# PE warm-up matmuls at kernel start, and small input DMAs held back behind the first x and conv work

A Trainium2 kernel in Tile, reviewed for correctness before it was run.

## The reference

~~~python
import math
import jax, jax.numpy as jnp
from jax import lax
import numpy as np
D_MODEL = 1024
BATCH = 1
SEQ = 512
DEPTH = 1
D_MIX = D_MODEL
D_CONV = D_MIX // 2
CONV_WIDTH = 3
N_ATT_HEADS = 4
ATT_VDIM = (D_MIX - D_CONV) // N_ATT_HEADS
ATT_QKDIM = ATT_VDIM // 2
D_QK = N_ATT_HEADS * 2 * ATT_QKDIM
D_V = N_ATT_HEADS * ATT_VDIM
D_IN_PROJ = 3 * D_CONV + 2 * D_QK + D_V
Q_BLOCK = 128
PEER_HEADS = 8
PEER_NKEYS = 128
PEER_NEXPERTS = PEER_NKEYS * PEER_NKEYS
PEER_TOPK = 16
PEER_DQ = 256
PEER_DHALF = PEER_DQ // 2
PEER_CHUNK = 128
LN_EPS = 1e-5
DEEPNORM_ALPHA = (2 * DEPTH) ** 0.25
DEEPNORM_BETA = (8 * DEPTH) ** -0.25
kernel_name = "hymba_conv_diffattn_peer_deepnorm"
def layer_norm(x, g, b):
    xf = x.astype(jnp.float32)
    mu = jnp.mean(xf, axis=-1, keepdims=True)
    var = jnp.mean(jnp.square(xf - mu), axis=-1, keepdims=True)
    y = (xf - mu) * lax.rsqrt(var + LN_EPS) * g.astype(jnp.float32) + b.astype(jnp.float32)
    return y.astype(x.dtype)
def rms_norm(x, g):
    xf = x.astype(jnp.float32)
    y = xf * lax.rsqrt(jnp.mean(jnp.square(xf), axis=-1, keepdims=True) + LN_EPS) * g.astype(jnp.float32)
    return y.astype(x.dtype)
def short_conv(h, w, b):
    s = h.shape[1]
    hp = jnp.pad(h, ((0, 0), (CONV_WIDTH - 1, 0), (0, 0)))
    y = b + w[CONV_WIDTH - 1] * h
    for j in range(CONV_WIDTH - 1):
        y = y + w[j] * hp[:, j:j + s]
    return y
def diff_attention(q, k, v, lam):
    b, s, h, _, d = q.shape
    nblk = s // Q_BLOCK
    scale = 1.0 / math.sqrt(d)
    qb = q.reshape(b, nblk, Q_BLOCK, h, 2, d).transpose(1, 0, 2, 3, 4, 5)
    kpos = jnp.arange(s)
    def one_block(args):
        i, qi = args
        sc = jnp.einsum('bqhpd,bkhpd->bhpqk', qi, k).astype(jnp.float32) * scale
        qpos = i * Q_BLOCK + jnp.arange(Q_BLOCK)
        mask = kpos[None, :] <= qpos[:, None]
        sc = jnp.where(mask, sc, -jnp.inf)
        p = jax.nn.softmax(sc, axis=-1)
        a = p[:, :, 0] - lam * p[:, :, 1]
        return jnp.einsum('bhqk,bkhd->bqhd', a.astype(v.dtype), v)
    out = lax.map(one_block, (jnp.arange(nblk), qb))
    return out.transpose(1, 0, 2, 3, 4).reshape(b, s, h, v.shape[-1])
def peer(x, wq, keys, u, v):
    b, s, d = x.shape
    t = b * s
    xt = x.reshape(t // PEER_CHUNK, PEER_CHUNK, d)
    def one_chunk(xc):
        q = (xc @ wq).reshape(PEER_CHUNK, PEER_HEADS, 2, PEER_DHALF)
        sc = jnp.einsum('chpd,hpnd->chpn', q, keys).astype(jnp.float32)
        s1, i1 = lax.top_k(sc[:, :, 0], PEER_TOPK)
        s2, i2 = lax.top_k(sc[:, :, 1], PEER_TOPK)
        cand = (s1[..., :, None] + s2[..., None, :]).reshape(PEER_CHUNK, PEER_HEADS, PEER_TOPK * PEER_TOPK)
        cidx = (i1[..., :, None] * PEER_NKEYS + i2[..., None, :]).reshape(PEER_CHUNK, PEER_HEADS, PEER_TOPK * PEER_TOPK)
        top_s, pos = lax.top_k(cand, PEER_TOPK)
        eidx = jnp.take_along_axis(cidx, pos, axis=-1)
        g = jax.nn.softmax(top_s, axis=-1).astype(xc.dtype)
        ue = u[eidx]
        act = jax.nn.gelu(jnp.einsum('chkd,cd->chk', ue, xc), approximate=False)
        ve = v[eidx]
        return jnp.einsum('chk,chkd->cd', g * act, ve)
    return lax.map(one_chunk, xt).reshape(b, s, d)
def setup_inputs(seed: int = 0) -> dict:
    key = jax.random.key(seed)
    ks = jax.random.split(key, 20)
    f32 = jnp.float32
    L, D = DEPTH, D_MODEL
    nrm = lambda k, shp: jax.random.normal(k, shp, f32)
    return {
        "x": nrm(ks[0], (BATCH, SEQ, D)),
        "w_in": nrm(ks[1], (L, D, D_IN_PROJ)) * D ** -0.5,
        "conv_w": nrm(ks[2], (L, CONV_WIDTH, D_CONV)) * CONV_WIDTH ** -0.5,
        "conv_b": nrm(ks[3], (L, D_CONV)) * 0.01,
        "lam_q1": nrm(ks[4], (L, ATT_QKDIM)) * 0.1,
        "lam_k1": nrm(ks[5], (L, ATT_QKDIM)) * 0.1,
        "lam_q2": nrm(ks[6], (L, ATT_QKDIM)) * 0.1,
        "lam_k2": nrm(ks[7], (L, ATT_QKDIM)) * 0.1,
        "subln_g": 1.0 + 0.01 * nrm(ks[8], (L, ATT_VDIM)),
        "w_out": nrm(ks[9], (L, D_MIX, D)) * D_MIX ** -0.5 * DEEPNORM_BETA,
        "ln1_g": 1.0 + 0.01 * nrm(ks[10], (L, D)),
        "ln1_b": 0.01 * nrm(ks[11], (L, D)),
        "peer_wq": nrm(ks[12], (L, D, PEER_HEADS * PEER_DQ)) * D ** -0.5,
        "peer_keys": nrm(ks[13], (L, PEER_HEADS, 2, PEER_NKEYS, PEER_DHALF)) * PEER_DHALF ** -0.5,
        "peer_u": nrm(ks[14], (L, PEER_NEXPERTS, D)) * D ** -0.5,
        "peer_v": nrm(ks[15], (L, PEER_NEXPERTS, D)) * DEEPNORM_BETA * PEER_HEADS ** -0.5,
        "ln2_g": 1.0 + 0.01 * nrm(ks[16], (L, D)),
        "ln2_b": 0.01 * nrm(ks[17], (L, D)),
    }
def reference(x, w_in, conv_w, conv_b, lam_q1, lam_k1, lam_q2, lam_k2, subln_g, w_out,
              ln1_g, ln1_b, peer_wq, peer_keys, peer_u, peer_v, ln2_g, ln2_b):
    b, s, _ = x.shape
    splits = [D_CONV, 2 * D_CONV, 3 * D_CONV, 3 * D_CONV + D_QK, 3 * D_CONV + 2 * D_QK]
    for l in range(DEPTH):
        proj = x @ w_in[l]
        gb, gc, hc, q, k, v = jnp.split(proj, splits, axis=-1)
        y_conv = gb * short_conv(gc * hc, conv_w[l], conv_b[l])
        lam_init = 0.8 - 0.6 * math.exp(-0.3 * l)
        lam = (jnp.exp(jnp.sum(lam_q1[l].astype(jnp.float32) * lam_k1[l].astype(jnp.float32)))
               - jnp.exp(jnp.sum(lam_q2[l].astype(jnp.float32) * lam_k2[l].astype(jnp.float32)))
               + lam_init)
        q = q.reshape(b, s, N_ATT_HEADS, 2, ATT_QKDIM)
        k = k.reshape(b, s, N_ATT_HEADS, 2, ATT_QKDIM)
        v = v.reshape(b, s, N_ATT_HEADS, ATT_VDIM)
        y_att = diff_attention(q, k, v, lam)
        y_att = rms_norm(y_att, subln_g[l]) * (1.0 - lam_init)
        y_mix = jnp.concatenate([y_conv, y_att.reshape(b, s, D_V)], axis=-1) @ w_out[l]
        x = layer_norm(DEEPNORM_ALPHA * x + y_mix, ln1_g[l], ln1_b[l])
        y_ffn = peer(x, peer_wq[l], peer_keys[l], peer_u[l], peer_v[l])
        x = layer_norm(DEEPNORM_ALPHA * x + y_ffn, ln2_g[l], ln2_b[l])
    return x
_drawn_inputs = setup_inputs
def setup_inputs(seed=0):
    import zlib
    import numpy as np
    out = dict(_drawn_inputs(seed))
    spreads = {}
    factors = {'conv_b': 101.33,
     'lam_k1': 4.734,
     'lam_q2': 5.042,
     'subln_g': 110.128,
     'ln1_g': 60.443,
     'ln1_b': 57.437,
     'ln2_g': 187.931,
     'ln2_b': 188.107}
    for name, (base, spread) in spreads.items():
        noise = np.random.default_rng([zlib.crc32(name.encode()), seed]).standard_normal(out[name].shape)
        drawn = base * np.exp(spread * noise) if base else spread * noise
        out[name] = __import__('jax').numpy.asarray(drawn.astype(out[name].dtype))
    for name, factor in factors.items():
        out[name] = (out[name] * factor).astype(out[name].dtype)
    return out
~~~

## The kernel before

This version passed the check below.

~~~python
from contextlib import ExitStack
import numpy as np
import concourse.bass as bass
import concourse.tile as tile
from concourse import mybir
from concourse.masks import make_identity, make_causal_mask
F32 = mybir.dt.float32
F32R = mybir.dt.float32r
F16 = mybir.dt.float16
BF16 = mybir.dt.bfloat16
U32 = mybir.dt.uint32
AF = mybir.ActivationFunctionType
ALU = mybir.AluOpType
AX = mybir.AxisListType
PSUM = bass.MemoryType.PSUM
DRAM = bass.MemoryType.DRAM
S, D = 512, 1024
NK = 8
NCH = 4
NH = 4
PH = 8
ALPHA = 2.0 ** 0.25
LAM_INIT = 0.2
EPS = 1e-5
ND = 384
NDC = 3
GCH = 3
TG = 16
PACE = 2.4
U_RATE = 0.74
PACED = mybir.DependencyInfo(mybir.DependencyClass.Sync, mybir.DependencyReason.SCHED_ONLY)
NTG = ND // TG
NT = 128
HS_BUFS = 42
NPOOL = 14
TAIL = 4
VR = 3
WB = 4
GA = 4
TK = ((0, 3), (3, 10), (10, 14))
GI2 = 8
GP = 3
GSCALE = 16384.0
def bcast(ap_row, n):
    return bass.AP(tensor=ap_row.tensor, offset=ap_row.offset, ap=[[0, 128], [1, n]])
def build(nc, tc, I, out, dbg=None):
    ctx = ExitStack()
    dbg = dbg or {}
    def load_pool(name, **kw):
        return tc.tile_pool(name=name, **kw)
    const = ctx.enter_context(load_pool("const", bufs=1, side="left"))
    ws = ctx.enter_context(load_pool("wstream", bufs=2, side="left"))
    keep = ctx.enter_context(load_pool("keep", bufs=1, side="left"))
    dram = ctx.enter_context(tc.tile_pool(name="dram", bufs=1, space=DRAM))
    psH = ctx.enter_context(tc.tile_pool(name="psH", bufs=2, space=PSUM))
    G_D = dram.tile([NTG, 128, NT + 8, TG], F32, name="G_D")
    SC_D = [dram.tile([128, 16, 128], F32, name=f"SC_D{j}") for j in range(2)]
    X1_D = dram.tile([NDC, 128, D], F32, name="X1_D")
    def split(raw, hi, lo, sub):
        nc.scalar.copy(out=hi, in_=raw)
        return sub.tensor_sub(lo, raw, hi.bitcast(F32))
    def wblock(src, sub, pool=ws):
        raw = pool.tile([128, 8, 128], F32, name="raw", bufs=3)
        hi = pool.tile([128, 8, 128], F32R, name="whi")
        lo = pool.tile([128, 8, 128], F32R, name="wlo")
        nc.sync.dma_start(out=raw.rearrange("p a b -> p (a b)"), in_=src)
        split(raw, hi, lo, sub)
        return hi, lo
    def mm3(ps, lh, ll, rh, rl, first, last):
        nc.tensor.matmul(ps, lh, rh, start=first, stop=False)
        nc.tensor.matmul(ps, lh, rl, start=False, stop=False)
        return nc.tensor.matmul(ps, ll, rh, start=False, stop=last)
    w0 = wblock(I["w_in"][12], nc.vector)
    xh = keep.tile([128, NK, S], F32R, name="xTh", tag="xTh")
    xl = keep.tile([128, NK, S], F32R, name="xTl", tag="xTl")
    with load_pool("xraw", bufs=4, side="left") as xp:
        for j in range(4):
            raw = xp.tile([128, 2, S], F32, name="xr")
            nc.sync.dma_start(out=raw, in_=I["xT"][:, 2 * j:2 * j + 2, :])
            split(raw, xh[:, 2 * j:2 * j + 2, :], xl[:, 2 * j:2 * j + 2, :], nc.vector)
    ident = const.tile([128, 128], F32, name="ident")
    make_identity(nc, ident)
    identb = const.tile([128, 128], BF16, name="identb")
    nc.vector.tensor_copy(identb, ident)
    cmask = const.tile([128, 128], BF16, name="cmask")
    make_causal_mask(nc, cmask, -1e30)
    cw = const.tile([128, 4, 3], F32, name="cw")
    nc.scalar.dma_start(out=cw, in_=I["conv_w"])
    cb = const.tile([128, 4], F32, name="cb")
    nc.scalar.dma_start(out=cb, in_=I["conv_b"])
    sg = const.tile([128, 1], F32, name="sg")
    nc.scalar.dma_start(out=sg, in_=I["subln_g"])
    nc.vector.tensor_scalar(sg, sg, 1.0 - LAM_INIT, None, op0=ALU.mult)
    lv = const.tile([128, 4, 64], F32, name="lv")
    for i, n in enumerate(("lam_q1", "lam_k1", "lam_q2", "lam_k2")):
        nc.scalar.dma_start(out=lv[:, i, :], in_=bcast(I[n], 64))
    lj = const.tile([128, 64], F32, name="lj")
    ls = const.tile([128, 2], F32, name="ls")
    for i in range(2):
        nc.vector.scalar_tensor_tensor(lj, lv[:, 2 * i, :], 1.0, lv[:, 2 * i + 1, :],
                                       op0=ALU.mult, op1=ALU.mult, accum_out=ls[:, i:i + 1])
    le = const.tile([128, 2], F32, name="le")
    nc.scalar.activation(le, ls, AF.Exp)
    nlam = const.tile([128, 1], F32, name="nlam")
    nc.vector.tensor_sub(nlam, le[:, 1:2], le[:, 0:1])
    nc.vector.tensor_scalar(nlam, nlam, -LAM_INIT, None, op0=ALU.add)
    x1 = keep.tile([128, D], F32, name="x1")
    def rsqrt_eps(o, i, scale, pool, n=1):
        a = pool.tile([128, n], F32, name="rsq_a", bufs=2)
        t = pool.tile([128, n], F32, name="rsq_t", bufs=2)
        nc.vector.tensor_scalar(a, i, scale, EPS, op0=ALU.mult, op1=ALU.add)
        nc.vector.reciprocal(o, a)
        nc.scalar.activation(o, o, AF.Sqrt)
        nc.vector.tensor_mul(t, o, o)
        nc.vector.scalar_tensor_tensor(t, t, -0.5, a, op0=ALU.mult, op1=ALU.mult)
        nc.vector.scalar_tensor_tensor(o, t, 1.5, o, op0=ALU.add, op1=ALU.mult)
    def layernorm(xr, tot, gb, pool, junk):
        nm = pool.tile([128, 1], F32, name="lnnm", bufs=2)
        nc.vector.tensor_scalar(nm, tot, -1.0 / D, None, op0=ALU.mult)
        ss = pool.tile([128, 1], F32, name="lnss", bufs=2)
        nc.scalar.activation(junk, xr, AF.Square, bias=nm, accum_out=ss)
        nc.vector.scalar_tensor_tensor(xr, xr, nm, gb[0], op0=ALU.add, op1=ALU.mult)
        rs = pool.tile([128, 1], F32, name="lnrs", bufs=2)
        rsqrt_eps(rs, ss, 1.0 / D, pool)
        nc.vector.scalar_tensor_tensor(xr, xr, rs, gb[1], op0=ALU.mult, op1=ALU.add)
    psT_ctx = ExitStack()
    psT = psT_ctx.enter_context(tc.tile_pool(name="psT", bufs=2, space=PSUM))
    psS_ctx = ExitStack()
    psS = psS_ctx.enter_context(tc.tile_pool(name="psS", bufs=2, space=PSUM))
    mix_ctx = ExitStack()
    mix = mix_ctx.enter_context(load_pool("mix", bufs=1, side="right"))
    wk = mix_ctx.enter_context(load_pool("wqtmp", bufs=2, side="right"))
    att_ctx = ExitStack()
    att = att_ctx.enter_context(load_pool("att", bufs=2, side="right"))
    ych = mix.tile([128, NK, S], F32R, name="ych")
    ycl = mix.tile([128, NK, S], F32R, name="ycl")
    lnb = mix.tile([128, 2, D], F32, name="ln1gb")
    qz = att.tile([128, NH, 2, S], F32, name="qz", bufs=1)
    kT = att.tile([128, NH, S], F32, name="kT", bufs=1)
    vS = att.tile([128, NCH, NH, 128], F32, name="vS", bufs=1)
    nc.gpsimd.memset(qz[64:128, :, 0, :], 0.0)
    nc.gpsimd.memset(qz[0:64, :, 1, :], 0.0)
    nc.scalar.dma_start(out=lnb[:, 0, :], in_=bcast(I["ln1_g"], D))
    nc.scalar.dma_start(out=lnb[:, 1, :], in_=bcast(I["ln1_b"], D))
    def proj(blk):
        hi, lo = w0 if blk == 12 else wblock(I["w_in"][blk], nc.vector)
        ps = psH.tile([128, S], F32, name="psH")
        for k in range(NK):
            mm3(ps, hi[:, k, :], lo[:, k, :], xh[:, k, :], xl[:, k, :], k == 0, k == NK - 1)
        return ps
    def attention(h, c, yr):
        w = (c + 1) * 128
        qs = slice(c * 128, w)
        sp = psS.tile([128, 2, S], F32, name="psS")
        for p in range(2):
            nc.tensor.matmul(sp[:, p, 0:w], qz[:, h, p, qs], kT[:, h, 0:w], start=True, stop=False)
            nc.tensor.matmul(sp[:, p, qs], identb, cmask, start=False, stop=True)
        mx = att.tile([128, 2], F32, name="mx", bufs=3)
        nc.vector.tensor_reduce(mx, sp[:, :, 0:w], axis=AX.X, op=ALU.max)
        nc.vector.tensor_scalar(mx, mx, -0.125, None, op0=ALU.mult)
        pr = att.tile([128, 2, S], F32, name="pr")
        l = att.tile([128, 2], F32, name="l", bufs=3)
        for p in range(2):
            nc.scalar.activation(pr[:, p, 0:w], sp[:, p, 0:w], AF.Exp, bias=mx[:, p:p + 1], scale=0.125,
                                 accum_out=l[:, p:p + 1])
        r = att.tile([128, 2], F32, name="r", bufs=3)
        nc.vector.reciprocal(r, l)
        cf = att.tile([128, 1], F32, name="cf", bufs=3)
        nc.vector.scalar_tensor_tensor(cf, r[:, 1:2], nlam, l[:, 0:1], op0=ALU.mult, op1=ALU.mult)
        nc.vector.scalar_tensor_tensor(pr[:, 0, 0:w], pr[:, 1, 0:w], cf, pr[:, 0, 0:w], op0=ALU.mult, op1=ALU.add)
        tp = psT.tile([128, S], F32, name="psT")
        for b in range(c + 1):
            nc.tensor.transpose(tp[:, b * 128:(b + 1) * 128], pr[:, 0, b * 128:(b + 1) * 128], ident)
        aT = att.tile([128, S], F32, name="aT")
        nc.scalar.copy(out=aT[:, 0:w], in_=tp[:, 0:w])
        yp = psT.tile([128, S], F32, name="psT")
        for b in range(c + 1):
            nc.tensor.matmul(yp[:, 0:128], aT[:, b * 128:(b + 1) * 128], vS[:, b, h, :], start=(b == 0), stop=(b == c))
        sq = att.tile([128, 128], F32, name="sq", bufs=1)
        nc.scalar.activation(sq, yp[:, 0:128], AF.Square, scale=r[:, 0:1], accum_out=ss[:, c, h:h + 1])
        nc.vector.tensor_scalar(yr[:, h, :], yp[:, 0:128], r[:, 0:1], None, op0=ALU.mult)
    ss = att.tile([128, NCH, NH], F32, name="ss", bufs=1)
    rs = att.tile([128, NCH, NH], F32, name="rs", bufs=1)
    yrow = [att.tile([128, NH, 128], F32, name=f"yrow{c}", bufs=1) for c in range(NCH)]
    for h in range(NH):
        ps = proj(12 + h)
        nc.scalar.copy(out=qz[0:64, h, 0, :], in_=ps[0:64])
        nc.scalar.copy(out=qz[64:128, h, 1, :], in_=ps[64:128])
        ps = proj(16 + h)
        nc.scalar.copy(out=kT[:, h, :], in_=ps)
        ps = proj(20 + h)
        vT = att.tile([128, S], F32, name="aT")
        nc.scalar.copy(out=vT, in_=ps)
        tp = psT.tile([128, S], F32, name="psT")
        for c in range(NCH):
            nc.tensor.transpose(tp[:, c * 128:(c + 1) * 128], vT[:, c * 128:(c + 1) * 128], ident)
        nc.vector.tensor_copy(vS[:, :, h, :], tp.rearrange("p (c d) -> p c d", c=NCH))
        for c in range(NCH):
            attention(h, c, yrow[c])
    def att_finish(cs):
        c0, c1 = cs[0], cs[-1] + 1
        fl = lambda t: t[:, c0:c1, :].rearrange("p c h -> p (c h)")
        rsqrt_eps(fl(rs), fl(ss), 1.0 / 128, att, len(cs) * NH)
        for c in cs:
            nc.vector.tensor_tensor(yrow[c], yrow[c], rs[:, c, :].unsqueeze(2).broadcast_to([128, NH, 128]), op=ALU.mult)
            tp = psT.tile([128, S], F32, name="psT")
            for h in range(NH):
                nc.tensor.transpose(tp[:, h * 128:(h + 1) * 128], yrow[c][:, h, :], ident)
            tv = tp.rearrange("p (h t) -> p h t", h=NH)
            hi, lo = ych[:, 4:8, c * 128:(c + 1) * 128], ycl[:, 4:8, c * 128:(c + 1) * 128]
            nc.scalar.activation(hi, tv, AF.Copy, scale=sg)
            nc.vector.scalar_tensor_tensor(lo, tv, sg, hi.bitcast(F32), op0=ALU.mult, op1=ALU.subtract)
    att_finish((0, 1, 2, 3))
    for i in range(4):
        cv = att.tile([128, 2, S], F32, name="pr")
        hc, y = cv[:, 0, :], cv[:, 1, :]
        nc.scalar.copy(out=hc, in_=proj(8 + i))
        hp = att.tile([128, S + 2], F32, name="hp", bufs=1)
        nc.vector.memset(hp[:, 0:2], 0.0)
        nc.vector.tensor_mul(hp[:, 2:], proj(4 + i), hc)
        nc.vector.tensor_scalar(y, hp[:, 2:], cw[:, i, 2:3], cb[:, i:i + 1], op0=ALU.mult, op1=ALU.add)
        nc.vector.scalar_tensor_tensor(y, hp[:, 0:S], cw[:, i, 0:1], y, op0=ALU.mult, op1=ALU.add)
        nc.vector.scalar_tensor_tensor(y, hp[:, 1:S + 1], cw[:, i, 1:2], y, op0=ALU.mult, op1=ALU.add)
        nc.vector.tensor_mul(y, proj(i), y)
        split(y, ych[:, i, :], ycl[:, i, :], nc.vector)
    x1h = keep.tile([128, NK, S], F32R, name="x1Th", tag="xTh")
    x1l = keep.tile([128, NK, S], F32R, name="x1Tl", tag="xTl")
    att_ctx.close()
    tk_ctx = ExitStack()
    tk = tk_ctx.enter_context(load_pool("topk", bufs=1, side="left"))
    iT = tk.tile([128, 2, ND, 2], F16, name="iT")
    gT = tk.tile([128, 2, ND, 2], F16, name="gT")
    scs = {}
    ow = mix_ctx.enter_context(load_pool("wout", bufs=2, side="right"))
    iota16 = const.tile([128, 16, 2], F16, name="iota16")
    nc.gpsimd.iota(iota16, pattern=[[1, 16], [0, 2]], base=0, channel_multiplier=0, allow_small_or_imprecise_dtypes=True)
    def top16(tk, vals, pos, src, n):
        t = tk.tile([128, 128], F32, name="rest", bufs=2)
        nc.vector.max(vals[:, 0:8], src)
        nc.vector.max_index(pos[:, 0:8], vals[:, 0:8], src)
        nc.vector.match_replace(t[:, 0:n], vals[:, 0:8], src, -3.0e38)
        nc.vector.max(vals[:, 8:16], t[:, 0:n])
        nc.vector.max_index(pos[:, 8:16], vals[:, 8:16], t[:, 0:n])
    def topk(tk, sc, nb):
        m = tk.tile([128, 2, PH, 16], F32, name="m", bufs=nb)
        ix = tk.tile([128, 2, PH, 16], U32, name="ix")
        for h in range(PH):
            for p in range(2):
                top16(tk, m[:, p, h, :], ix[:, p, h, :], sc[:, 2 * h + p, :], 128)
        ixf = tk.tile([128, 2, 16, PH], F16, name="ixf")
        nc.vector.tensor_copy(ixf.rearrange("p c a h -> p c h a"), ix)
        cand = sc[:, 0:7, :].rearrange("p a b -> p (a b)").rearrange("p (h n) -> p h n", n=112)
        nc.vector.tensor_tensor(
            cand[:, :, 0:64].rearrange("p h (a b) -> p h a b", b=16),
            m[:, 0, :, 0:4].unsqueeze(3).broadcast_to([128, PH, 4, 16]),
            m[:, 1, :, :].unsqueeze(2).broadcast_to([128, PH, 4, 16]), op=ALU.add)
        nc.vector.tensor_tensor(
            cand[:, :, 64:112].rearrange("p h (a b) -> p h a b", b=4),
            m[:, 0, :, 4:16].unsqueeze(3).broadcast_to([128, PH, 12, 4]),
            m[:, 1, :, 0:4].unsqueeze(2).broadcast_to([128, PH, 12, 4]), op=ALU.add)
        tsc = tk.tile([128, PH, 16], F32, name="tsc")
        pos = tk.tile([128, PH, 16], U32, name="pos")
        for h in range(PH):
            top16(tk, tsc[:, h, :], pos[:, h, :], cand[:, h, :], 112)
        g = tk.tile([128, 16, PH], F32, name="g", bufs=nb)
        gx = tk.tile([128, PH, 16], F32, name="gx")
        nc.vector.tensor_tensor(gx, tsc, tsc[:, :, 0:1].broadcast_to([128, PH, 16]), op=ALU.subtract)
        nc.scalar.activation(gx, gx, AF.Exp)
        gs = tk.tile([128, PH], F32, name="gs")
        nc.vector.tensor_reduce(gs, gx, axis=AX.X, op=ALU.add)
        nc.vector.reciprocal(gs, gs)
        nc.vector.tensor_tensor(g.rearrange("p k h -> p h k"), gx, gs.unsqueeze(2).broadcast_to([128, PH, 16]), op=ALU.mult)
        u1 = tk.tile([128, PH, 16], U32, name="u1")
        u2 = tk.tile([128, PH, 16], U32, name="u2")
        ab = tk.tile([128, 2, 16, PH], F16, name="ab")
        abv = ab.rearrange("p c k h -> p c h k")
        nc.vector.tensor_scalar(u1, pos, 4, None, op0=ALU.logical_shift_right)
        nc.vector.tensor_scalar(u2, pos, 2, None, op0=ALU.logical_shift_right)
        nc.vector.scalar_tensor_tensor(abv[:, 0], u2, 12.0, u1, op0=ALU.subtract, op1=ALU.max)
        u3 = tk.tile([128, PH, 16], U32, name="u3")
        u4 = tk.tile([128, PH, 16], U32, name="u4")
        nc.vector.tensor_scalar(u3, pos, 12, None, op0=ALU.bitwise_and)
        nc.vector.tensor_scalar(u4, pos, 3, None, op0=ALU.bitwise_and)
        nc.vector.scalar_tensor_tensor(u3, pos, 64.0, u3, op0=ALU.is_lt, op1=ALU.mult)
        nc.vector.tensor_tensor(abv[:, 1], u3, u4, op=ALU.add)
        idf = tk.tile([128, 2, 128], F32, name="idf", bufs=nb)
        e = sc.rearrange("p a b -> p (a b)").bitcast(F16).rearrange("p (c a n) -> p c a n", c=2, a=16)
        for p in range(2):
            nc.vector.tensor_tensor(
                e[:, p].rearrange("p a (n e) -> p a n e", e=2),
                ab[:, p].rearrange("p k h -> p (k h)").rearrange("p (n e) -> p n e", e=2).unsqueeze(1).broadcast_to([128, 16, 64, 2]),
                iota16.unsqueeze(2).broadcast_to([128, 16, 64, 2]), op=ALU.is_equal)
            nc.vector.tensor_tensor(
                e[:, p].rearrange("p a (k h) -> p a k h", h=PH), e[:, p].rearrange("p a (k h) -> p a k h", h=PH),
                ixf[:, p].unsqueeze(2).broadcast_to([128, 16, 16, PH]), op=ALU.mult)
        for n in (8, 4, 2):
            nc.vector.tensor_tensor(e[:, :, 0:n], e[:, :, 0:n], e[:, :, n:2 * n], op=ALU.add)
        nc.vector.tensor_tensor(idf, e[:, :, 0], e[:, :, 1], op=ALU.add)
        return idf, g
    def topk_transpose(c, idf, g):
        cs = slice(c * 128, (c + 1) * 128)
        tp = psG.tile([128, 4, 128], F32, name="psX", bufs=1)
        for p in range(2):
            nc.tensor.transpose(tp[:, p, :], idf[:, p], ident)
        nc.tensor.transpose(tp[:, 2, :], g.rearrange("p k h -> p (k h)"), ident)
        for e in range(2):
            nc.scalar.copy(out=iT[:, :, cs, e], in_=tp[:, 0:2, :])
            nc.scalar.activation(gT[:, 0, cs, e], tp[:, 2, :], AF.Copy, scale=GSCALE)
        for e in range(2):
            nc.vector.scalar_tensor_tensor(gT[:, 1, cs, e], tp[:, 2, :], GSCALE, gT[:, 0, cs, e],
                                           op0=ALU.mult, op1=ALU.subtract)
    def out_proj(pair):
        acc = [psS.tile([128, 2, S], F32, name="psS") for _ in range(2)]
        for k in range(NK):
            hi, lo = wblock(I["w_out"][k * 128:(k + 1) * 128, :], nc.gpsimd if k % 2 else nc.vector, ow if pair else ws)
            hi, lo = hi.rearrange("p a b -> p (a b)"), lo.rearrange("p a b -> p (a b)")
            for j in range(2):
                cs = slice((2 * pair + j) * 128, (2 * pair + j + 1) * 128)
                for hf in range(2):
                    fs = slice(hf * 512, (hf + 1) * 512)
                    mm3(acc[j][:, hf, :], ych[:, k, cs], ycl[:, k, cs], hi[:, fs], lo[:, fs], k == 0, k == NK - 1)
        for j in range(2):
            c = 2 * pair + j
            if c == GCH:
                xr = x1
            else:
                xr = wk.tile([128, D], F32, name="xr")
            nc.scalar.dma_start(out=xr, in_=I["x"][c * 128:(c + 1) * 128, :])
            tot = wk.tile([128, 1], F32, name="tot")
            nc.vector.scalar_tensor_tensor(xr, xr, ALPHA, acc[j].rearrange("p a b -> p (a b)"),
                                           op0=ALU.mult, op1=ALU.add, accum_out=tot)
            junk = wk.tile([128, D], F32, name="lnj", bufs=1)
            layernorm(xr, tot, (lnb[:, 0, :], lnb[:, 1, :]), wk, junk)
            if pair == 0:
                tps = [psT.tile([128, 4, 128], F32, name="psT") for _ in range(2)]
            else:
                tps = psS.tile([128, 2, S], F32, name="psS").rearrange("p a (k t) -> p a k t", k=4)
                tps = [tps[:, 0], tps[:, 1]]
            for g in range(2):
                tp = tps[g]
                for k in range(4):
                    nc.tensor.transpose(tp[:, k, :], xr[:, (4 * g + k) * 128:(4 * g + k + 1) * 128], ident)
                hi = x1h[:, 4 * g:4 * g + 4, c * 128:(c + 1) * 128]
                lo = x1l[:, 4 * g:4 * g + 4, c * 128:(c + 1) * 128]
                nc.scalar.copy(out=hi, in_=tp)
                nc.vector.tensor_sub(lo, tp, hi.bitcast(F32))
            if c != GCH:
                nc.scalar.dma_start(out=X1_D[c], in_=xr)
    def scores(pair):
        if pair == 0:
            for c in range(2):
                scs[c] = tk.tile([128, 16, 128], F32, name="sc", bufs=2)
        ts = slice(pair * 256, (pair + 1) * 256)
        for hp_ in range(16):
            hi, lo = wblock(I["wq"][hp_], nc.gpsimd)
            ps = psH.tile([128, S], F32, name="psH")
            for k in range(NK):
                mm3(ps[:, 0:256], hi[:, k, :], lo[:, k, :], x1h[:, k, ts], x1l[:, k, ts], k == 0, k == NK - 1)
            qT = wk.tile([128, 256], F32, name="qT")
            nc.scalar.copy(out=qT, in_=ps[:, 0:256])
            if hp_ % 4 == 0:
                spp = [psT.tile([128, 4, 128], F32, name="psT") for _ in range(2)]
                ky = wk.tile([128, 4, 128], F32, name="ky")
                nc.scalar.dma_start(out=ky, in_=I["keysT"][:, hp_:hp_ + 4, :])
            for j in range(2):
                c = 2 * pair + j
                nc.tensor.matmul(spp[j][:, hp_ % 4, :], qT[:, j * 128:(j + 1) * 128], ky[:, hp_ % 4, :],
                                 start=True, stop=True)
                if hp_ % 4 == 3:
                    if pair == 0:
                        nc.scalar.copy(out=scs[c][:, hp_ - 3:hp_ + 1, :], in_=spp[j])
                    else:
                        st = wk.tile([128, 4, 128], F32, name="scst")
                        nc.scalar.copy(out=st, in_=spp[j])
                        nc.scalar.dma_start(out=SC_D[j][:, hp_ - 3:hp_ + 1, :], in_=st)
    out_proj(0)
    scores(0)
    out_proj(1)
    psS_ctx.close()
    g_ps = ExitStack()
    psG = g_ps.enter_context(tc.tile_pool(name="psG", bufs=3, space=PSUM))
    scores(1)
    mix_ctx.close()
    hs_ctx = ExitStack()
    hsp = hs_ctx.enter_context(load_pool("hs", bufs=HS_BUFS, side="right"))
    hidden = {}
    def dense_u(j):
        uh, ul = wblock(I["uT"][j], nc.gpsimd if j < NPOOL else nc.vector)
        ps = psH.tile([128, S], F32, name="psH")
        for k in range(NK):
            mm = mm3(ps[:, 0:ND], uh[:, k, :], ul[:, k, :], x1h[:, k, 0:ND], x1l[:, k, 0:ND], k == 0, k == NK - 1)
        hs = hsp.tile([128, ND], F32, name="hs")
        nc.scalar.activation(hs, ps[:, 0:ND], AF.Gelu)
        hidden[j] = hs
        return mm
    picked = []
    for c in range(NDC):
        if c == 2:
            scs[c] = tk.tile([128, 16, 128], F32, name="sc", bufs=2)
            nc.sync.dma_start(out=scs[c], in_=SC_D[0])
        picked.append(topk(tk, scs[c], 2))
    for c in range(NDC):
        for j in range(*TK[c]):
            mm = dense_u(j)
        with tc.issue_after(mm.ins):
            topk_transpose(c, *picked[c])
    g_ctx = ExitStack()
    gp = g_ctx.enter_context(load_pool("onehot", bufs=2, side="right"))
    iox = gp.tile([128, 128], F16, name="iox", bufs=1)
    nc.gpsimd.iota(iox, pattern=[[1, 128]], base=0, channel_multiplier=0, allow_small_or_imprecise_dtypes=True)
    ioxb = iox.rearrange("p (n e) -> p n e", e=2).unsqueeze(1).broadcast_to([128, TG, 64, 2])
    pairs = lambda t: t.rearrange("p t (n e) -> p t n e", e=2)
    for tb in range(NTG):
        stg = gp.tile([128, 128, TG], F32, name="stg")
        tsl = slice(tb * TG, (tb + 1) * TG)
        bc = lambda ap: ap.unsqueeze(2).broadcast_to([128, TG, 64, 2])
        oa = gp.tile([128, TG, 128], F16, name="oa")
        bh = gp.tile([128, TG, 128], F16, name="bh")
        bl = gp.tile([128, TG, 128], F16, name="bl")
        nc.vector.tensor_tensor(pairs(oa), ioxb, bc(iT[:, 0, tsl, :]), op=ALU.is_equal)
        nc.vector.tensor_tensor(pairs(bl), ioxb, bc(iT[:, 1, tsl, :]), op=ALU.is_equal)
        nc.vector.tensor_tensor(pairs(bh), pairs(bl), bc(gT[:, 0, tsl, :]), op=ALU.mult)
        nc.vector.tensor_tensor(pairs(bl), pairs(bl), bc(gT[:, 1, tsl, :]), op=ALU.mult)
        for o0 in range(0, TG, 4):
            ps = psG.tile([128, 4, 128], F32, name="psG")
            for t in range(4):
                q = o0 + t
                nc.tensor.matmul(ps[:, t, :], oa[:, q, :], bh[:, q, :], start=True, stop=False)
                nc.tensor.matmul(ps[:, t, :], oa[:, q, :], bl[:, q, :], start=False, stop=True)
            nc.scalar.activation(stg[:, :, o0:o0 + 4], ps.rearrange("p t i -> p i t"), AF.Copy, scale=1.0 / GSCALE)
        nc.scalar.dma_start(out=G_D[tb][:, 0:NT, :], in_=stg)
    g_ctx.close()
    g_ps.close()
    psT_ctx.close()
    tk_ctx.close()
    vp = hs_ctx.enter_context(load_pool("vstream", bufs=2, side="right"))
    psA = hs_ctx.enter_context(tc.tile_pool(name="psA", bufs=1, space=PSUM))
    acc = [psA.tile([128, 2, 512], F32, name=f"acc{c}") for c in range(NDC)]
    idx = keep.tile([128, 2, 128], U32, name="idx")
    gw = keep.tile([128, 128], F32, name="gw")
    dots = keep.tile([128, 128], F32, name="dots")
    tots = keep.tile([128, NCH], F32, name="tots")
    ln2 = []
    t3_ctx = ExitStack()
    t3 = t3_ctx.enter_context(load_pool("topk_g", bufs=1, side="left"))
    sc3 = t3.tile([128, 16, 128], F32, name="sc")
    nc.scalar.dma_start(out=sc3, in_=SC_D[1])
    ga_ctx = ExitStack()
    ga = None
    def gather_steps():
        with tc.issue_after(gate):
            idf, g = topk(t3, sc3, 1)
        for p in range(2):
            nc.vector.scalar_tensor_tensor(idx[:, p, :], idf[:, p], 128.0, idf[:, 1 - p], op0=ALU.mult, op1=ALU.add)
        nc.vector.tensor_copy(gw, g.rearrange("p k h -> p (k h)"))
        t3_ctx.close()
        nonlocal ga
        ga = ga_ctx.enter_context(load_pool("gather", bufs=GA, side="left"))
        yield
        def fetch(p, k):
            t = ga.tile([128, D], F32, name="row")
            ins = nc.gpsimd.indirect_dma_start(out=t, out_offset=None, in_=I["uv"[p]],
                                               in_offset=bass.IndirectOffsetOnAxis(ap=idx[:, p, k:k + 1], axis=0))
            if gate is not None:
                tc.add_manual_dep(ins.ins, gate.name, PACED, reason="gathers keep pace with the expert tiles")
            return t
        for k in range(128):
            t = fetch(0, k)
            nc.vector.scalar_tensor_tensor(t, t, 1.0, x1, op0=ALU.mult, op1=ALU.mult, accum_out=dots[:, k:k + 1])
            yield
        nc.scalar.activation(dots, dots, AF.Gelu)
        nc.vector.tensor_mul(gw, gw, dots)
        nc.vector.tensor_scalar(x1, x1, ALPHA, None, op0=ALU.mult)
        for k in range(128):
            t = fetch(1, k)
            nc.vector.scalar_tensor_tensor(x1, t, gw[:, k:k + 1], x1, op0=ALU.mult, op1=ALU.add,
                                           accum_out=tots[:, GCH:GCH + 1] if k == 127 else None)
            yield
    def finish(c, xr):
        junk = vp.tile([128, D], F32, name="vr", bufs=VR)
        layernorm(xr, tots[:, c:c + 1], ln2, keep, junk)
        nc.sync.dma_start(out=out[c * 128:(c + 1) * 128, :], in_=xr)
    steps = gather_steps()
    gt, gate = [None] * GP, None
    ahead = {}
    def load_v(j, pool):
        vr = vp.tile([128, D], F32, name="vr", bufs=VR)
        vh, vl = (pool.tile([128, D], F32R, name=n) for n in (("vh", "vl") if pool is vp else ("whi", "wlo")))
        nc.sync.dma_start(out=vr, in_=I["v"][j * 128:(j + 1) * 128, :])
        split(vr, vh, vl, nc.vector)
        return vh, vl
    def dense_w(j):
        nonlocal gate
        hs = hidden.pop(j)
        n = NTG // GP
        for p in range(GP):
            a = -(p * GI2 // GP) % GI2
            if j == 0 or j % GI2 == a:
                e = min(j + (GI2 if j % GI2 == a else a), NT)
                t = vp.tile([128, n, GI2, TG], F32, name="gt", bufs=GP + 1)
                nc.sync.dma_start(out=t[:, :, 0:e - j, :],
                                  in_=G_D[p * n:(p + 1) * n, :, j:e, :].rearrange("g i a t -> i g a t"))
                gt[p] = (t, j)
        vh, vl = ahead.pop(j, None) or load_v(j, vp)
        hv = hs.rearrange("p (g t) -> p g t", t=TG)
        for p in range(GP):
            t, j0 = gt[p]
            hp = hv[:, p * n:(p + 1) * n, :]
            nc.vector.tensor_tensor(hp, hp, t[:, :, j - j0, :], op=ALU.mult)
        wh = vp.tile([128, ND], F32R, name="wh", bufs=WB)
        wl = vp.tile([128, ND], F32R, name="wl", bufs=WB)
        gate = split(hs, wh, wl, nc.vector).ins
        return vh, vl, wh, wl
    def dense_v(j, c, vh, vl, wh, wl):
        cs = slice(c * 128, (c + 1) * 128)
        for hf in range(2):
            fs = slice(hf * 512, (hf + 1) * 512)
            mm3(acc[c][:, hf, :], wh[:, cs], wl[:, cs], vh[:, fs], vl[:, fs], j == 0, j == NT - 1)
    nu = len(hidden)
    while nu < HS_BUFS:
        dense_u(nu)
        nu += 1
    due = 0.0
    for j in range(NT - TAIL):
        w = dense_w(j)
        for c in range(NDC):
            dense_v(j, c, *w)
        if nu < min(NT, HS_BUFS + (j + 1) * U_RATE):
            dense_u(nu)
            nu += 1
            if nu == NT:
                for n in ("ln2_g", "ln2_b"):
                    t = ws.tile([128, D], F32, name="raw", bufs=3)
                    nc.scalar.dma_start(out=t, in_=bcast(I[n], D))
                    ln2.append(t)
                for t in (NT - 2, NT - 1):
                    ahead[t] = load_v(t, ws)
        if j >= 2:
            due += PACE
            while due >= 1:
                due -= 1
                next(steps, None)
    for _ in steps:
        pass
    finish(GCH, x1)
    last = [dense_w(j) for j in range(NT - TAIL, NT)]
    for c in range(NDC):
        xr = ga.tile([128, D], F32, name="row")
        nc.sync.dma_start(out=xr, in_=X1_D[c])
        for i in range(TAIL):
            dense_v(NT - TAIL + i, c, *last[i])
        nc.vector.scalar_tensor_tensor(xr, xr, ALPHA, acc[c].rearrange("p a b -> p (a b)"),
                                       op0=ALU.mult, op1=ALU.add, accum_out=tots[:, c:c + 1])
        finish(c, xr)
    ga_ctx.close()
    hs_ctx.close()
    ctx.close()
def layout(x, w_in, conv_w, conv_b, lam_q1, lam_k1, lam_q2, lam_k2, subln_g, w_out,
           ln1_g, ln1_b, peer_wq, peer_keys, peer_u, peer_v, ln2_g, ln2_b):
    a = {k: np.asarray(v) for k, v in locals().items()}
    c = np.ascontiguousarray
    blocks = lambda w: c(w.reshape(8, 128, -1, 128).transpose(2, 1, 0, 3)).reshape(-1, 128, 1024)
    u = a["peer_u"][0]
    return {
        "x": c(a["x"][0]),
        "xT": c(a["x"][0].T.reshape(8, 128, 512).transpose(1, 0, 2)),
        "w_in": blocks(a["w_in"][0]),
        "conv_w": c(a["conv_w"][0].reshape(3, 4, 128).transpose(2, 1, 0)),
        "conv_b": c(a["conv_b"][0].reshape(4, 128).T),
        "lam_q1": c(a["lam_q1"]), "lam_k1": c(a["lam_k1"]),
        "lam_q2": c(a["lam_q2"]), "lam_k2": c(a["lam_k2"]),
        "subln_g": c(a["subln_g"][0].reshape(128, 1)),
        "w_out": c(a["w_out"][0]),
        "ln1_g": c(a["ln1_g"]), "ln1_b": c(a["ln1_b"]),
        "wq": blocks(a["peer_wq"][0]),
        "keysT": c(a["peer_keys"][0].reshape(16, 128, 128).transpose(2, 0, 1)),
        "uT": c(u.reshape(128, 128, 8, 128).transpose(1, 3, 2, 0)).reshape(128, 128, 1024),
        "u": c(u),
        "v": c(a["peer_v"][0].reshape(128, 128, 1024).transpose(1, 0, 2)).reshape(16384, 1024),
        "ln2_g": c(a["ln2_g"]), "ln2_b": c(a["ln2_b"]),
    }
def kernel(**inputs):
    import concourse.bacc as bacc
    from concourse.bass_utils import run_bass_kernel_spmd
    nc = bacc.Bacc("TRN2", target_bir_lowering=False, num_devices=1)
    arrays = layout(**inputs)
    I = {k: nc.dram_tensor(k, v.shape, mybir.dt.from_np(v.dtype), kind="ExternalInput").ap() for k, v in arrays.items()}
    out = nc.dram_tensor("out", (S, D), F32, kind="ExternalOutput").ap()
    with tile.TileContext(nc, schedule_with_timeline_sim=True) as tc:
        build(nc, tc, I, out)
    r = run_bass_kernel_spmd(nc, [arrays], core_ids=[0])
    return r.results[0]["out"].reshape(1, S, D)
~~~

## The change

The kernel opens with 14 bf16 matmuls on a zeroed tile, so that TensorE is already busy and warm when the first projection's operands arrive. The small parameter loads and the lambda arithmetic move into `small_inputs()`, which is issued on ScalarE and VectorE only after the last split of `xT`. The loads of `ln1_g`, `ln1_b`, `x` and `keysT` are ordered behind the first conv block's copy. This keeps early DMA bandwidth and queue time for the weights and `xT`.

~~~diff
--- before.py
+++ after.py
@@ -36,8 +36,9 @@
 TAIL = 4
 VR = 3
 WB = 4
 GA = 4
+WARM = 14
 TK = ((0, 3), (3, 10), (10, 14))
 GI2 = 8
 GP = 3
 GSCALE = 16384.0
@@ -55,10 +56,11 @@
     psH = ctx.enter_context(tc.tile_pool(name="psH", bufs=2, space=PSUM))
     G_D = dram.tile([NTG, 128, NT + 8, TG], F32, name="G_D")
     SC_D = [dram.tile([128, 16, 128], F32, name=f"SC_D{j}") for j in range(2)]
     X1_D = dram.tile([NDC, 128, D], F32, name="X1_D")
+    copied = [None]
     def split(raw, hi, lo, sub):
-        nc.scalar.copy(out=hi, in_=raw)
+        copied[0] = nc.scalar.copy(out=hi, in_=raw)
         return sub.tensor_sub(lo, raw, hi.bitcast(F32))
     def wblock(src, sub, pool=ws):
         raw = pool.tile([128, 8, 128], F32, name="raw", bufs=3)
         hi = pool.tile([128, 8, 128], F32R, name="whi")
@@ -69,42 +71,49 @@
     def mm3(ps, lh, ll, rh, rl, first, last):
         nc.tensor.matmul(ps, lh, rh, start=first, stop=False)
         nc.tensor.matmul(ps, lh, rl, start=False, stop=False)
         return nc.tensor.matmul(ps, ll, rh, start=False, stop=last)
+    warm = const.tile([128, S], BF16, name="warm")
+    nc.vector.memset(warm, 0.0)
+    wps = psH.tile([128, S], F32, name="psH")
+    for _ in range(WARM):
+        nc.tensor.matmul(wps, warm[:, 0:128], warm, start=True, stop=True)
     w0 = wblock(I["w_in"][12], nc.vector)
     xh = keep.tile([128, NK, S], F32R, name="xTh", tag="xTh")
     xl = keep.tile([128, NK, S], F32R, name="xTl", tag="xTl")
     with load_pool("xraw", bufs=4, side="left") as xp:
         for j in range(4):
             raw = xp.tile([128, 2, S], F32, name="xr")
             nc.sync.dma_start(out=raw, in_=I["xT"][:, 2 * j:2 * j + 2, :])
-            split(raw, xh[:, 2 * j:2 * j + 2, :], xl[:, 2 * j:2 * j + 2, :], nc.vector)
+            xsub = split(raw, xh[:, 2 * j:2 * j + 2, :], xl[:, 2 * j:2 * j + 2, :], nc.vector)
+    xcopy = copied[0]
     ident = const.tile([128, 128], F32, name="ident")
     make_identity(nc, ident)
     identb = const.tile([128, 128], BF16, name="identb")
     nc.vector.tensor_copy(identb, ident)
     cmask = const.tile([128, 128], BF16, name="cmask")
     make_causal_mask(nc, cmask, -1e30)
+    sg = const.tile([128, 1], F32, name="sg")
+    nlam = const.tile([128, 1], F32, name="nlam")
     cw = const.tile([128, 4, 3], F32, name="cw")
-    nc.scalar.dma_start(out=cw, in_=I["conv_w"])
     cb = const.tile([128, 4], F32, name="cb")
-    nc.scalar.dma_start(out=cb, in_=I["conv_b"])
-    sg = const.tile([128, 1], F32, name="sg")
-    nc.scalar.dma_start(out=sg, in_=I["subln_g"])
-    nc.vector.tensor_scalar(sg, sg, 1.0 - LAM_INIT, None, op0=ALU.mult)
-    lv = const.tile([128, 4, 64], F32, name="lv")
-    for i, n in enumerate(("lam_q1", "lam_k1", "lam_q2", "lam_k2")):
-        nc.scalar.dma_start(out=lv[:, i, :], in_=bcast(I[n], 64))
-    lj = const.tile([128, 64], F32, name="lj")
-    ls = const.tile([128, 2], F32, name="ls")
-    for i in range(2):
-        nc.vector.scalar_tensor_tensor(lj, lv[:, 2 * i, :], 1.0, lv[:, 2 * i + 1, :],
-                                       op0=ALU.mult, op1=ALU.mult, accum_out=ls[:, i:i + 1])
-    le = const.tile([128, 2], F32, name="le")
-    nc.scalar.activation(le, ls, AF.Exp)
-    nlam = const.tile([128, 1], F32, name="nlam")
-    nc.vector.tensor_sub(nlam, le[:, 1:2], le[:, 0:1])
-    nc.vector.tensor_scalar(nlam, nlam, -LAM_INIT, None, op0=ALU.add)
+    def small_inputs():
+        nc.scalar.dma_start(out=cw, in_=I["conv_w"])
+        nc.scalar.dma_start(out=cb, in_=I["conv_b"])
+        nc.scalar.dma_start(out=sg, in_=I["subln_g"])
+        nc.vector.tensor_scalar(sg, sg, 1.0 - LAM_INIT, None, op0=ALU.mult)
+        lv = const.tile([128, 4, 64], F32, name="lv")
+        for i, n in enumerate(("lam_q1", "lam_k1", "lam_q2", "lam_k2")):
+            nc.scalar.dma_start(out=lv[:, i, :], in_=bcast(I[n], 64))
+        lj = const.tile([128, 64], F32, name="lj")
+        ls = const.tile([128, 2], F32, name="ls")
+        for i in range(2):
+            nc.vector.scalar_tensor_tensor(lj, lv[:, 2 * i, :], 1.0, lv[:, 2 * i + 1, :],
+                                           op0=ALU.mult, op1=ALU.mult, accum_out=ls[:, i:i + 1])
+        le = const.tile([128, 2], F32, name="le")
+        nc.scalar.activation(le, ls, AF.Exp)
+        nc.vector.tensor_sub(nlam, le[:, 1:2], le[:, 0:1])
+        nc.vector.tensor_scalar(nlam, nlam, -LAM_INIT, None, op0=ALU.add)
     x1 = keep.tile([128, D], F32, name="x1")
     def rsqrt_eps(o, i, scale, pool, n=1):
         a = pool.tile([128, n], F32, name="rsq_a", bufs=2)
         t = pool.tile([128, n], F32, name="rsq_t", bufs=2)
@@ -139,10 +148,8 @@
     kT = att.tile([128, NH, S], F32, name="kT", bufs=1)
     vS = att.tile([128, NCH, NH, 128], F32, name="vS", bufs=1)
     nc.gpsimd.memset(qz[64:128, :, 0, :], 0.0)
     nc.gpsimd.memset(qz[0:64, :, 1, :], 0.0)
-    nc.scalar.dma_start(out=lnb[:, 0, :], in_=bcast(I["ln1_g"], D))
-    nc.scalar.dma_start(out=lnb[:, 1, :], in_=bcast(I["ln1_b"], D))
     def proj(blk):
         hi, lo = w0 if blk == 12 else wblock(I["w_in"][blk], nc.vector)
         ps = psH.tile([128, S], F32, name="psH")
         for k in range(NK):
@@ -183,8 +190,11 @@
     rs = att.tile([128, NCH, NH], F32, name="rs", bufs=1)
     yrow = [att.tile([128, NH, 128], F32, name=f"yrow{c}", bufs=1) for c in range(NCH)]
     for h in range(NH):
         ps = proj(12 + h)
+        if h == 0:
+            with tc.issue_after(xcopy.ins), tc.issue_after(xsub.ins):
+                small_inputs()
         nc.scalar.copy(out=qz[0:64, h, 0, :], in_=ps[0:64])
         nc.scalar.copy(out=qz[64:128, h, 1, :], in_=ps[64:128])
         ps = proj(16 + h)
         nc.scalar.copy(out=kT[:, h, :], in_=ps)
@@ -222,8 +232,10 @@
         nc.vector.scalar_tensor_tensor(y, hp[:, 0:S], cw[:, i, 0:1], y, op0=ALU.mult, op1=ALU.add)
         nc.vector.scalar_tensor_tensor(y, hp[:, 1:S + 1], cw[:, i, 1:2], y, op0=ALU.mult, op1=ALU.add)
         nc.vector.tensor_mul(y, proj(i), y)
         split(y, ych[:, i, :], ycl[:, i, :], nc.vector)
+        if i == 0:
+            y0 = copied[0]
     x1h = keep.tile([128, NK, S], F32R, name="x1Th", tag="xTh")
     x1l = keep.tile([128, NK, S], F32R, name="x1Tl", tag="xTl")
     att_ctx.close()
     tk_ctx = ExitStack()
@@ -231,8 +243,11 @@
     iT = tk.tile([128, 2, ND, 2], F16, name="iT")
     gT = tk.tile([128, 2, ND, 2], F16, name="gT")
     scs = {}
     ow = mix_ctx.enter_context(load_pool("wout", bufs=2, side="right"))
+    with tc.issue_after(y0.ins):
+        nc.scalar.dma_start(out=lnb[:, 0, :], in_=bcast(I["ln1_g"], D))
+        nc.scalar.dma_start(out=lnb[:, 1, :], in_=bcast(I["ln1_b"], D))
     iota16 = const.tile([128, 16, 2], F16, name="iota16")
     nc.gpsimd.iota(iota16, pattern=[[1, 16], [0, 2]], base=0, channel_multiplier=0, allow_small_or_imprecise_dtypes=True)
     def top16(tk, vals, pos, src, n):
         t = tk.tile([128, 128], F32, name="rest", bufs=2)
@@ -324,9 +339,10 @@
             if c == GCH:
                 xr = x1
             else:
                 xr = wk.tile([128, D], F32, name="xr")
-            nc.scalar.dma_start(out=xr, in_=I["x"][c * 128:(c + 1) * 128, :])
+            with tc.issue_after(y0.ins):
+                nc.scalar.dma_start(out=xr, in_=I["x"][c * 128:(c + 1) * 128, :])
             tot = wk.tile([128, 1], F32, name="tot")
             nc.vector.scalar_tensor_tensor(xr, xr, ALPHA, acc[j].rearrange("p a b -> p (a b)"),
                                            op0=ALU.mult, op1=ALU.add, accum_out=tot)
             junk = wk.tile([128, D], F32, name="lnj", bufs=1)
@@ -360,9 +376,10 @@
             nc.scalar.copy(out=qT, in_=ps[:, 0:256])
             if hp_ % 4 == 0:
                 spp = [psT.tile([128, 4, 128], F32, name="psT") for _ in range(2)]
                 ky = wk.tile([128, 4, 128], F32, name="ky")
-                nc.scalar.dma_start(out=ky, in_=I["keysT"][:, hp_:hp_ + 4, :])
+                with tc.issue_after(y0.ins):
+                    nc.scalar.dma_start(out=ky, in_=I["keysT"][:, hp_:hp_ + 4, :])
             for j in range(2):
                 c = 2 * pair + j
                 nc.tensor.matmul(spp[j][:, hp_ % 4, :], qT[:, j * 128:(j + 1) * 128], ky[:, hp_ % 4, :],
                                  start=True, stop=True)
~~~

## The check

The check is the build for the chip, then a run in the instruction-level simulator with its race detector on. The run must end, and the outputs must be finite and agree with the reference within bounds. The ways it can end:

A. it passes
B. a data race: two accesses to the same memory (SBUF, PSUM or DRAM) that nothing orders
C. a semaphore race: a wait that different increments can meet, or an increment or clear that is not ordered with a wait and can change what the wait sees
D. deadlock or hang: instructions wait on each other for ever, whether the build finds the cycle, the simulator stops, or the run times out
E. NaN or inf turns up in an output or on the way
F. wrong values: finite, but they differ from the reference by more than the check allows
G. a read of memory that was never written or still holds another tile's data, or an access out of bounds
H. the build refuses the kernel: no space, an operand or instruction that the hardware rules do not allow, or a check of the builder such as low-precision accumulation
I. the chip stops the program with an error

## The review, before the run

**SBUF space (least trusted).** `warm` adds 512 bf16, or 1024 bytes per partition, to `const`, which lives for the whole kernel. Totals per partition with 32-byte padding:
- Left base: `const` 3616, `ws` 28672, `keep` 39264, total 71552.
- Attention phase: base, `mix` 40960, `wqtmp` 22912 and `att` 56608 give 192032.
- Output projection and scores: base, `topk` 34336, `mix` and `wqtmp` 63872, `wout` 28672 give 198432.
- One-hot phase: base, `topk` 34336, `hs` 42 × 1536 = 64512, `onehot` 41216 give 211616.
- Dense phase: base, `topk_g` 17440, `hs` 64512, `vstream` 57344 give 210848.

The Trainium skill's SBUF page gives about 208 KiB usable, or 212992 bytes. The worst phase therefore leaves about 1.3 KiB. That is thin, but it fits unless some reservation beyond the DMA scratch is larger than that.

**PSUM.** `wps` takes one of the two `psH` slots, so no bank is added. `psH` 2, `psT` 2 and `psS` 4 make 8 banks. `proj(12)` takes the other slot. `proj(16)` reuses the `wps` slot after the warm matmuls, which are its only accessors. Both sides write from TensorE, which completes matmuls in order. The first real matmul there has `start=(k == 0)`. By the skill's PSUM page that clears the written bits and overwrites, so nothing from the warm-up accumulates. Nobody reads `wps`.

**Warm operands.** `nc.vector.memset(warm, 0.0)` writes all 512 columns before either operand is read, and the dependency is tracked. The shapes are 128×128 stationary, 128×512 moving and 512 fp32 out, exactly one bank.

**Deferred parameters.** `cw`, `cb`, `sg` and `nlam` are created early and first written in `small_inputs()`. The call is traced in the `h == 0` branch after `proj(12)`. The first readers come later in the trace: `nlam` in `attention(0, 0)`, `sg` in `att_finish`, `cw` and `cb` in the conv loop. Each read therefore gets a real dependency on its write. `lv`, `lj`, `ls` and `le` each have their own single slot and are made once. Creating `const` tiles late already happened with `iota16`.

**`lnb`.** Its DMAs now follow `att_ctx.close()`, but `lnb` belongs to `mix`, which stays open until after `scores(1)`. The first read is `layernorm` in `out_proj(0)`, later in the trace.

**Captured instructions.** `xcopy = copied[0]` is taken right after the `xT` loop, before any other split, so it is that loop's last ScalarE copy. `xsub` is the matching VectorE subtract. In the conv loop, `split(y, ...)` comes after all three `proj` calls, so `y0` is the copy into `ych[:, 0, :]` and not a weight split. `.ins` was already used on the results of `split` and `mm3`.

**Cycles.** The `issue_after` edges only order work on one engine, and each points to an earlier instruction. `xcopy` and `xsub` need only `xT`. `y0` needs conv weights, `cw` and `cb`, but none of `lnb`, `xr` or `ky`. The first write to `xr` or `ky` waits for `y0`, and `y0` uses no `wqtmp` slot. No loop closes. The two nested contexts sit on different engines; ScalarE-issued DMAs and the `Exp` follow `xcopy`, and VectorE ops follow `xsub`.

**Races.** The new edges carry no semaphore and no data dependency rests on them. All data ordering is still derived from tile accesses, DMA completion included.

**Numerics.** No arithmetic on a path to the output changes.

Remaining doubts are the SBUF margin and whether the builder accepts nested `issue_after`.

Chances: A 89%, B 1%, C 1%, D 2%, E 0.5%, F 1%, G 1%, H 4%, I 0.5%.
Forecast: A

## The result

The version passed the check. It also gave the right result on a Trainium2 chip.

## Which parts matter

Each of these was run through the same check:

- the change without its part at lines 328 to 364 (from `nc.scalar.dma_start(out=xr, in_=I["x"][c * 128:(c + 1) * 128, :])`) of the kernel before: passed the check

## Why

The change moves loads and adds work that nothing reads, so the question is whether each reader still follows its writer and whether everything still fits. The pass, and the right result on a chip, settle the outcome. The reasons below are read from the code, except where a run is named.

**Deferred parameters.** `cw`, `cb`, `sg` and `nlam` are created early but written only in `small_inputs()`. That call stands after `ps = proj(12 + h)` under `if h == 0`, ahead of every `attention` call. `attention` is the first reader of `nlam`. `att_finish` reads `sg`, and the conv loop reads `cw` and `cb`, both further down. Each read therefore finds a recorded write and waits for it. Had the call been placed after the head loop, `attention` would have read `nlam` with no earlier write to depend on (not run).

**Ordering edges.** `issue_after` edges order work on one engine and carry no data, so the danger is a cycle. `xcopy` and `xsub` need only the `xT` loads. `y0` is taken after `split(y, ych[:, i, :], ycl[:, i, :], nc.vector)`, so it depends on `cw` and `cb` through `y`. Those two loads wait for `xcopy`, not for `y0`. The loads that wait for `y0` fill `lnb`, `xr` and `ky`, and no conv block reads any of these. A manual dependency that held the loads of `small_inputs()` behind `y0`, with the call left where it is, would have closed a loop: `y0` needs `cw`, and the load of `cw` would wait for `y0` (not run).

**What the part run decides.** The part spans lines 328 to 364 of the kernel before, which hold the loads of both `xr` and `ky`. With `with tc.issue_after(y0.ins):` removed from both, the kernel still passed. Those edges are not what keeps `xr` and `ky` correct. The tile dependencies do: `scalar_tensor_tensor(xr, xr, ALPHA, ...)` and the matmul on `ky[:, hp_ % 4, :]` read what the DMAs wrote. The edge on `lnb` has the same form, but was not run without.

**Late `lnb` loads.** They now follow `att_ctx.close()`, but `lnb` comes from `mix`, which closes only after `scores(1)`. Its first reader, `layernorm` in `out_proj(0)`, comes later in the code. Placing the loads after `out_proj(0)` would have left that read without a writer (not run).

**Warm-up matmuls.** `nc.vector.memset(warm, 0.0)` covers all 512 columns before the matmuls read them. `wps` is an ordinary `psH` tile, so it takes one of two existing slots and no new bank. When a later `psH` tile takes that slot again, its first matmul has `start` true through `k == 0`. The skill's PSUM page says that such a matmul clears the written bits of the bank and overwrites. The leftover of the warm-up itself is zeros, since both operands are zero. Nothing reads `wps`.

**Space.** `warm` adds 1024 bytes per partition for the whole kernel. By the review's count the fullest phase is the one-hot phase at 211616 bytes, against about 208 KiB (212992 bytes) usable on the skill's SBUF page. The build accepted it, so it fits. By that count a further 512-column fp32 tile in `const`, 2048 bytes, would not (not run).

The evidence does not show the builder's exact limit or padding. It also does not show whether the warm-up or the delayed loads save any time.

## On a chip

The chip run gave the right result, so correctness is not left open for the inputs that were run. No timing is shown: the skill's TensorE page says the array clock rises after roughly 3.4 µs of activity in a free-running window, so whether 14 warm-up matmuls reach the fast clock before `proj(12)`, and hold it, is not settled by the simulator pass or by the chip's correct output.

## The review in hindsight

The forecast was right. The deciding steps were the reader-after-writer walk ("The first readers come later in the trace") and the cycle check ("`y0` needs conv weights, `cw` and `cb`, but none of `lnb`, `xr` or `ky`"). With the `lnb` paragraph, they cover the loads that moved or gained an edge. The part run agrees with "no data dependency rests on them" for the edges on `xr` and `ky`.

The SBUF sum was the other useful step. It listed the phases with numbers and found the margin in the one-hot phase, not in the attention phase where the new code mostly sits. The build accepted the kernel, which fits that count but does not confirm each figure in it.

The other doubt left open at the end was "whether the builder accepts nested `issue_after`". The code before the run had only single uses of it, so nothing printed could close that; the passing build does.

## What to carry to other kernels

When loads are moved later, list the first reader of each tile and confirm that its write still comes earlier in the code and that its pool is still open. When an ordering edge is added, list what its target needs and confirm that none of the delayed loads feeds it. When a tile is added to a pool that lives for the whole kernel, add up the fullest phase, which may be far from the changed lines. When scratch matmuls write a shared PSUM slot, check that the slot's next user is ordered after them and that its first matmul starts its group.
